# A change to a kernel

A Trainium2 kernel in raw Bass. Each change is traced through the code before it is run; then its result is given, and at the end why.

## The inputs

From the reference program:

~~~python
D_MODEL = 1024
BATCH = 1
SEQ = 512
DEPTH = 1
GLA_HEADS = 4
GLA_DK = D_MODEL // 2
GLA_DV = D_MODEL
GLA_GATE_RANK = 16
GLA_TAU = 16.0
GLA_CHUNK = 64
DSA_HEADS = 8
DSA_HEAD_DIM = 128
DSA_LATENT = 256
IDX_HEADS = 8
IDX_DIM = 64
DSA_TOPK = 256
Q_BLOCK = 128
PEER_HEADS = 8
PEER_NKEYS = 128
PEER_NEXPERTS = PEER_NKEYS * PEER_NKEYS
PEER_DKEY = 256
PEER_TOPK = 16
PEER_TOKEN_BLOCK = 128
NORM_EPS = 1e-6
IN_SIZES = (GLA_DK, GLA_DK, GLA_DV, GLA_DV, GLA_GATE_RANK,
            DSA_HEADS * DSA_HEAD_DIM, DSA_LATENT, IDX_HEADS * IDX_DIM, IDX_DIM, IDX_HEADS,
            D_MODEL, D_MODEL)
IN_TOTAL = sum(IN_SIZES)
DEPTH_2 = 2
N_MIXERS = 2
EXPAND = 2
D_INNER = EXPAND * D_MODEL
POOL_WINDOWS = (2, 4, 8, 16)
N_POOL_GROUPS = len(POOL_WINDOWS)
POOL_GROUP_DIM = D_INNER // N_POOL_GROUPS
SB_HEADS = 16
SB_QK_DIM = 64
SB_V_DIM = D_INNER // SB_HEADS
SB_QK_WIDTH = SB_HEADS * SB_QK_DIM
RMS_EPS = 1e-6
N_POOL_LAYERS = (DEPTH_2 + 1) // 2
N_SB_LAYERS = DEPTH_2 // 2
def setup_inputs(seed=0):
    out = dict(first_inputs(seed))
    for name, value in second_inputs(seed + 1).items():
        if name != "x":
            out[name + "_2"] = value
    return out
def setup_inputs(seed=0):
    import zlib
    import numpy as np
    out = dict(_drawn_inputs(seed))
    spreads = {}
    factors = {'gla_b_gate': 7.435,
     'gla_norm_g': 4.142,
     'dsa_kv_norm_g': 3.523,
     'norm_g_2': 3.241,
     'pool_scale_2': 5.688,
     'norm_f_2': 2.718}
    for name, (base, spread) in spreads.items():
        noise = np.random.default_rng([zlib.crc32(name.encode()), seed]).standard_normal(out[name].shape)
        drawn = base * np.exp(spread * noise) if base else spread * noise
        out[name] = __import__('jax').numpy.asarray(drawn.astype(out[name].dtype))
    for name, factor in factors.items():
        out[name] = (out[name] * factor).astype(out[name].dtype)
    return out
~~~

## The kernel

This version passes the check below. Parts that the changes do not touch are left out, as marked.

~~~python
import concourse.bass as bass
from concourse import mybir
P = 128
F32 = mybir.dt.float32
F32R = mybir.dt.float32r
BF16 = mybir.dt.bfloat16
U32 = mybir.dt.uint32
I32 = mybir.dt.int32
ACT = mybir.ActivationFunctionType
ALU = mybir.AluOpType
AX = mybir.AxisListType
S = 512
TT = S // P
D = 1024
KT = D // P
# ... lines 16 to 18 left out
DH, LAT, IH, IDD, TOPK = 8, 256, 8, 64, 128
PH, NK, PK = 8, 128, 16
ET = 8
NCHUNK = NK // ET
# ... lines 23 to 26 left out
TG = 32
# ... lines 28 to 32 left out
W_L1, W_G, W_ZA, W_A, W_ZB, W_B, W_O = 0, 24, 40, 48, 56, 64, 72
# ... lines 34 to 36 left out
W_V = W_Q + 2 * PH + NK
W_POOL = W_V + NK
W_SB = W_POOL + 64
W_END = W_SB + 64
RAW, SPLIT = 4, 2
# ... lines 42 to 46 left out
              [(256, 256, 128), (896, 384, 128)], [(384, 384, 128)]]
class Steps:
    def __init__(self, sem, *names):
# ... lines 50 to 90 stand in the diff
    def sb(name, shape, dt, kb):
        return nc.alloc_sbuf_tensor_at(name, shape, dt, offset=base + int(kb * 1024))
    xT = sb("xT", [P, KT, S], F32, 0)
    ah = sb("ah", [P, KT, S], F32R, 16)
    al = sb("al", [P, KT, S], F32R, 32)
    raw = [sb(f"raw{i}", [P, D], F32, 48 + 4 * i) for i in range(RAW)]
    wh = [sb(f"wh{i}", [P, D], F32R, 64 + 4 * i) for i in range(SPLIT)]
    wl = [sb(f"wl{i}", [P, D], F32R, 72 + 4 * i) for i in range(SPLIT)]
# ... lines 99 to 157 left out
    score = sb("score", [P, S], F32, 190)
# ... lines 159 to 163 left out
    bh = sb("bh", [P, KT, S], F32R, 137)
    bl = sb("bl", [P, KT, S], F32R, 153)
    qlat = sb("qlat", [P, 2, S], F32, 169)
# ... lines 167 to 172 left out
    rowstat = sb("rowstat", [P, 3, DH * TT], F32, 196.5)
# ... lines 174 to 185 left out
    bexp = sb("bexp", [P, TT, PK], F32, 109.5)
    bsum = sb("bsum", [P, TT], F32, 109.75)
# ... lines 188 to 194 stand in the diff
    hotb = sb("hotb", [P, 8, P], BF16, 149)
    stage = sb("stage", [P, 2, NK, TG], F32, 151)
    act_out = sb("act_out", [P, 4, S], F32, 183)
    act_in = sb("act_in", [P, 2, ET, S], F32, 89)
# ... lines 199 to 201 left out
    gt = sb("gt", [P, 2, S // TG, ET * TG], F32, 141)
# ... lines 203 to 211 left out
    sv = sb("sv", [P, TT, D], F32, 137)
    SW = 1280
# ... lines 214 to 219 left out
    sa = sb("sa", [P, SW], F32, 196)
    slb1 = sb("slb1", [P, SW], F32, 201)
    slb = [slb0, slb1]
    outT = sb("outT", [P, KT, S], F32, 121)
    psum = nc.alloc_psum_tensor("psum", [P, 8, S], F32)
    acc = [psum[:, i, :] for i in range(4)]
    aux = [psum[:, 4 + i, :] for i in range(4)]
    aux3 = psum[:, 4:7, :].rearrange("p a n -> p (a n)")[:, 0:SW]
    acc3 = psum[:, 1:4, :].rearrange("p a n -> p (a n)")[:, 0:SW]
    gate_table = nc.dram_tensor("gate_table", (S // TG, P, NK * TG), F32, kind="Internal").ap()
    act_table = nc.dram_tensor("act_table", (NK, P, S), F32, kind="Internal").ap()
    sem = nc.alloc_semaphore
# ... lines 232 to 236 left out
    weights_split = sem("weights_split")
    split_step = sem("split_step")
    tile_done = sem("tile_done")
    evacuated = sem("evacuated")
# ... lines 241 to 248 left out
    nxn_done, nhi_done, nlo_done, nout_done = sem("nxn_done"), sem("nhi_done"), sem("nlo_done"), sem("nout_done")
    out_stored = sem("out_stored")
    GP = Steps(sem("gla_pe"), "gate", "attn", "ket", "kv0", "kv1", "kv2", "kv3", "o", "ms")
    GA = Steps(sem("gla_act"), "abs", "exp", "ln", "eb", "enb", "ekd", "ket", "sq0", "sq1", "std")
    GD = Steps(sem("gla_dve"), "min", "logalpha", "cumsum", "dif", "qd", "ki", "ke", "attn",
               *[f"s{c}" for c in range(1, 8)], "rstd", "og0", "og1", "y0", "y1")
    CP = Steps(sem("ckv_pe"), "ms", "iw", "ckvn")
# ... lines 256 to 265 left out
    y_step, y_hi, y_lo = sem("y_step"), sem("y_hi"), sem("y_lo")
# ... lines 267 to 270 left out
    sT_mm, sT_step = sem("slotT_mm"), sem("slotT_step")
    HOT = Steps(sem("hot_step"), "key1", "key2", "gates")
    table_mm, table_out = sem("table_mm"), sem("table_out")
    table_stored = [sem("table_stored0"), sem("table_stored1")]
    act_stored = [sem(f"act_stored{j}") for j in range(4)]
    chunk_here = [sem("chunk_here0"), sem("chunk_here1")]
# ... lines 277 to 279 left out
    SB = {name: sem("sb_" + name) for name in ("qk", "cum", "o",
                                               "abs", "exp", "ln", "hi", "a", "yhi",
                                               "lb", "lo", "mask", "losplit", "sum", "amask", "y", "ylo")}
# ... lines 283 to 291 left out
    for half in range(2):
# ... lines 293 to 302 left out
        def load(table, first, count, w, width=D):
# ... lines 304 to 315 left out
        for name, first, w, end in lin_segments[1:]:
# ... lines 317 to 324 left out
        for half in range(2):
# ... lines 326 to 329 left out
        for half in range(2):
# ... lines 331 to 334 left out
    def _(pool):
        steps = [
# ... lines 337 to 351 left out
        for ins in (
# ... lines 353 to 356 left out
            pool.affine_select(out=block_causal[:, :], in_=block_causal[:, :], compare_op=ALU.is_ge, fill=0.0,
                               base=0, pattern=[[1, P]], channel_multiplier=-1),
# ... lines 359 to 369 left out
        def split(w, j, g, width, first=False):
            s = j % SPLIT
            pool.wait_ge(raw_here[j], 16 * (g + 1))
            if not first:
                pool.wait_ge(tile_done, w - SPLIT + 1)
            pool.tensor_tensor(wh[s][:, 0:width], raw[j][:, 0:width], zero[:, 0:1].broadcast_to([P, width]),
                               ALU.add).then_inc(split_step, 1)
            pool.wait_ge(split_step, w + 1)
            pool.tensor_tensor(wl[s][:, 0:width], raw[j][:, 0:width], wh[s][:, 0:width].bitcast(F32),
                               ALU.subtract).then_inc(weights_split, 1)
        for j in range(RAW):
            split(j, j, 0, D, first=j < SPLIT)
        for w, count, width in [(RAW, W_POOL + 16 - RAW, D), (W_POOL + 16, 8, D // 2), (W_POOL + 24, 24, D),
                                (W_POOL + 48, 8, D // 2), (W_POOL + 56, W_END - W_POOL - 56, D)]:
            with pool.Fori(0, count // RAW) as g:
# ... lines 385 to 387 left out
    def _(pe):
        def products(out, whi, wlo, ahi, alo, start, stop):
# ... lines 390 to 406 stand in the diff
                    lin(w + 4 * g + j, j, hi, lo)
            groups(pe, count // 4, four)
        def lin_tokens(w, turns, hi, lo):
            def turn(g):
                for j in range(4):
                    pe.wait_ge(weights_split, w + 4 * g + j + 1)
                    if j == 0:
                        pe.wait_ge(evacuated, w + 4 * g)
                    s = j % SPLIT
                    for kk in range(2):
                        k = 2 * j + kk
                        cols = slice(S * kk, S * kk + S)
                        for t in range(TT):
                            tok = slice(P * t, P * t + P)
                            first, last = k == 0, k == KT - 1
                            pe.matmul(acc[t], hi[:, k, tok], wh[s][:, cols], start=first, stop=False,
                                      skip_group_check=True)
                            pe.matmul(acc[t], lo[:, k, tok], wh[s][:, cols], start=False, stop=False,
                                      skip_group_check=True)
                            mm = pe.matmul(acc[t], hi[:, k, tok], wl[s][:, cols], start=False, stop=last,
                                           skip_group_check=True)
                    mm.then_inc(tile_done, 1)
            groups(pe, turns, turn)
        def norm(o):
            for k in range(KT):
                pe.wait_ge(nsq_done, KT * o + k + 1)
                pe.matmul(aux[0], ones[:, :], nsq[:, k % 2, :], start=k == 0, stop=k == KT - 1)\
# ... lines 434 to 442 stand in the diff
        pe.wait_ge(small_here, NSMALL)
        for item in SEQ_G:
            kind = item[0]
            if kind == "ckv":
# ... lines 447 to 454 left out
                for t in range(TT):
                    for c in range(2):
                        mm = pe.transpose(psum[:, 5 + t // 2, LAT * (t % 2) + P * c:LAT * (t % 2) + P * c + P],
# ... lines 458 to 465 stand in the diff
                    pe.wait_ge(GD.sem, GD.at(h - 1, "og1"))
                else:
# ... lines 468 to 470 left out
            elif kind == "attn":
# ... lines 472 to 484 left out
            elif kind == "kv":
                h, t = item[1:]
                if t == 0:
                    pe.wait_ge(GA.sem, GA.at(h, "ket"))
                    pe.wait_ge(GD.sem, GD.at(h, "attn"))
# ... lines 490 to 498 left out
            elif kind == "o":
                h = item[1]
                pe.wait_ge(GD.sem, GD.at(h, "s7"))
                for v in range(2):
# ... lines 503 to 508 left out
                    for c in range(1, 8):
                        tok = slice(CH * c, CH * c + CH)
# ... lines 511 to 516 stand in the diff
                mm.then_inc(GP.sem, 1)
            elif kind == "idx":
                tt, h = item[1:]
# ... lines 520 to 522 left out
                else:
                    pe.wait_ge(evacuated, W_G)
                    pe.wait_ge(CD.sem, CD.at(0, "iw"))
                rows = slice(IDD * (h % 2), IDD * (h % 2) + IDD)
                pe.matmul(aux[3][:, 0:P * (tt + 1)], iq[rows, h // 2, P * tt:P * tt + P],
                          ik[rows, 0:P * (tt + 1)], start=True, stop=True).then_inc(idx_mm, 1)
# ... lines 529 to 541 stand in the diff
                if h >= 2:
                    pe.wait_ge(DA_v, h - 1)
                elif h == 0:
                    pe.wait_ge(GA.sem, GA.at(GH - 1, "std"))
                    pe.wait_ge(idx_relu, 3 * IH)
                    pe.wait_ge(evacuated, W_ZA)
# ... lines 548 to 550 left out
            elif kind == "score":
# ... lines 552 to 572 left out
            elif kind == "out":
                h = item[1]
                pe.wait_ge(pT_out, TT * (h + 1))
                if h + 1 < DH:
                    pe.wait_ge(DA_q, h + 2)
                for c in range(2):
                    for b in range(TT):
# ... lines 580 to 585 stand in the diff
                mm.then_inc(DP_v, 1)
# ... lines 587 to 600 stand in the diff
                    pe.wait_ge(sel, NSEL * (h - 2) + 24)
                for t in range(TT):
                    mm = pe.matmul(aux[2 * (h % 2) + side][:, P * t:P * t + P], pq[:, h % 2, side, P * t:P * t + P],
                                   keys[:, side, :], start=True, stop=True)
                mm.then_inc(ps_mm, 1)
            for t in range(3, 2 + UH):
                lin(w + t, t % 4, ah, al)
        lin_loop(W_U, 4, ah, al)
        pe.wait_ge(sel, NSEL * PH)
        for part in range(3):
            for t in range(TT):
                mm = pe.transpose(aux[part][:, P * t:P * t + P], slots[:, part, t, :], ident[:, :])
            mm.then_inc(sT_mm, 1)
        lin_loop(W_U + 4, 4, ah, al)
# ... lines 615 to 632 left out
        def experts(g, first=False, last=False):
            for e in range(2 * ET):
                v = W_V + 2 * ET * g + e
                pe.wait_ge(weights_split, v + 1)
                if first and e == 0:
                    pe.wait_ge(evacuated, W_V)
                    pe.wait_ge(table_out, S // 4)
                pe.wait_ge(e_lo, 2 * ET * g + e + 1)
                for d in range(KT):
                    cols = slice(P * d, P * d + P)
                    mm = products(psum[:, (d + 4) % 8, :], wh[e % 2][:, cols], wl[e % 2][:, cols], eh[:, e % 4, :],
                                  el[:, e % 4, :], first and e == 0, last and e == 2 * ET - 1)
                mm.then_inc(tile_done, 1)
        experts(0, first=True)
        with pe.Fori(1, NCHUNK // 2 - 1) as g:
            experts(g)
# ... lines 649 to 658 stand in the diff
                lin(w + 16 + n, n % 4, ch, cl, k0=n // 4 * 4, kt=4)
# ... lines 660 to 666 stand in the diff
            q, k = sqk[rows, hd // 2, :], sqk[rows, 4 + hd // 2, :]
            if i:
                pe.wait_ge(SB["lo"], i)
            for b in range(TT):
                for at, c0, n in SB_REGIONS[b]:
                    mm = pe.matmul(aux3[:, at:at + n], k[:, P * b:P * b + P], q[:, c0:c0 + n],
                                   start=True, stop=True, skip_group_check=True)
# ... lines 674 to 683 stand in the diff
                    scores(i + 1)
                pe.wait_ge(SB["losplit"], i + 1)
                if i:
                    pe.wait_ge(SB["sum"], i)
# ... lines 688 to 700 left out
                mm.then_inc(SB["cum"], 1)
                pe.wait_ge(weights_split, w + 16 + hd + 1)
                pe.wait_ge(evacuated, w + 16 + hd)
                s = hd % SPLIT
                for kk in range(KT):
                    cols = slice(P * kk, P * kk + P)
                    mm = products(acc[0], wh[s][:, cols], wl[s][:, cols], ah[:, kk, :], al[:, kk, :],
                                  kk == 0, kk == KT - 1)
                mm.then_inc(tile_done, 1)
                pe.wait_ge(SB["amask"], i + 1)
# ... lines 711 to 721 left out
    def _(act):
        def evac(w, j, dst, func=ACT.Copy, done=None, scale=1.0):
            act.wait_ge(tile_done, w + 1 if done is None else done)
            act.activation(dst, acc[j], func, scale=scale).then_inc(evacuated, 1)
        def evac_loop(w, count, dst, func=ACT.Copy, scale=1.0):
# ... lines 727 to 735 left out
        def evac_tokens(w, turns, dst):
            for g in range(turns):
                for j in range(4):
                    evac(w, j, dst[:, j, S * g:S * g + S], done=w + 4 * g + 4)
        def norm(o, ready, base, split=None, shift=None, per=1):
            for k in range(KT):
                act.wait_ge(ready, base if ready is xin_here else base + per * (k + 1))
# ... lines 743 to 749 left out
            if split is not None:
                for k in range(KT):
                    act.wait_ge(nxn_done, KT * split + k + 1)
                    act.activation(ah[:, k, :], nxn[:, k % 2, :], ACT.Identity,
                                   bias=zero[:, 0:1] if shift is None else shift[:, k:k + 1]).then_inc(nhi_done, 1)
# ... lines 755 to 772 left out
        for item in SEQ_G:
            kind = item[0]
            if kind == "ckv":
                act.wait_ge(evacuated, 4)
                for k in range(2):
                    act.activation(gt1[:, k, :], ckv[:, k, :], ACT.Square).then_inc(CA.sem, 1)
                act.wait_ge(CP.sem, CP.at(0, "ms"))
                act.activation(nstd[:, :], aux[0], ACT.Sqrt, scale=1.0 / LAT, bias=eps[:, :]).then_inc(CA.sem, 1)
                act.wait_ge(CP.sem, CP.at(0, "ckvn"))
                for b in range(2):
# ... lines 783 to 790 stand in the diff
                    act.wait_ge(GD.sem, GD.at(h, "ke"))
                    evac(w, w % 4, qk[:, 2 * h + r - 2, :])
            elif kind == "prep":
# ... lines 794 to 808 left out
            elif kind == "attn":
# ... lines 810 to 812 left out
            elif kind == "o":
                h = item[1]
# ... lines 815 to 820 stand in the diff
                tt, h = item[1:]
                i = (tt - 1) * IH + h
# ... lines 823 to 833 left out
        for item in SEQ_D:
            kind = item[0]
            if kind == "ga":
# ... lines 837 to 844 stand in the diff
                h = item[1]
                act.wait_ge(DP_q, h + 1)
                for c in range(2):
                    ins = act.activation(qlat[:, c, :], aux[2 + c], ACT.Copy)
                ins.then_inc(DA_q, 1)
            elif kind == "score":
# ... lines 851 to 858 left out
            elif kind == "out":
                h = item[1]
                act.wait_ge(DP_o, h + 1)
# ... lines 862 to 867 stand in the diff
                    load_head(h + 2)
        act.wait_ge(evacuated, W_ZB)
        act.wait_ge(DA_v, DH)
        for n in range(KT):
            act.activation(bh[:, n, :], qk[:, n, :], ACT.Copy).then_inc(db_hi, 1)
        evac_loop(W_ZB, 8, zb, ACT.Sigmoid)
        for n in range(KT):
            act.wait_ge(y_step, n + 1)
            act.activation(ah[:, n, :], gr[:, n, :], ACT.Copy).then_inc(y_hi, 1)
        norm(1, evacuated, W_O, split=1, shift=shift2)
        def gelu(w, bank, u, j, turn, first=False):
            if not first:
                act.wait_ge(act_stored[j], 16 * turn)
            evac(w, bank, act_out[:, j, :], ACT.Gelu)
            act.wait_ge(evacuated, w + 1)
            act.dma_start(item_of(act_table, u), act_out[:, j, :]).then_inc(act_stored[j], 16)
        for h in range(PH):
            for side in range(2):
                w = W_Q + (2 + UH) * h + side
                if h == 0 and side == 0:
                    act.wait_ge(evacuated, W_Q)
                if h >= 2:
                    act.wait_ge(ps_mm, 2 * (h - 2) + side + 1)
                evac(w, w % 4, pq[:, h % 2, side, :])
            for t in range(UH):
                u = UH * h + t
                gelu(W_Q + (2 + UH) * h + 2 + t, (2 + t) % 4, u, u % 4, u // 4, first=u < 4)
                if t == UH - 2:
                    act.wait_ge(sel, NSEL * h + SEL_SHIFTED)
                    act.activation(bexp[:, :, :], bexp[:, :, :], ACT.Exp).then_inc(sel_exp, 1)
# ... lines 898 to 903 stand in the diff
                half = b // 4
                for q in (2 * b, 2 * b + 1):
                    act.wait_ge(table_mm, 16 * g + q + 1)
                    if q % 8 == 0 and not first:
# ... lines 908 to 910 left out
                if b % 4 == 3:
                    act.wait_ge(table_out, 16 * g + 2 * b + 2)
                    act.dma_start(item_of(gate_table, 2 * g + half),
                                  stage[:, half, :, :].rearrange("p b t -> p (b t)")).then_inc(table_stored[half], 16)
# ... lines 915 to 934 stand in the diff
                for e in range(ET * half, ET * half + ET):
                    i = 2 * ET * g + e
                    act.wait_ge(e_mul, i + 1)
                    act.wait_ge(tile_done, W_V + i - 3)
                    act.activation(eh[:, e % 4, :], act_m[:, e % 2, :], ACT.Copy).then_inc(e_hi, 1)
                if first and half == 0:
# ... lines 941 to 947 stand in the diff
        experts(NCHUNK // 2 - 1, last=True)
        norm(2, evacuated, W_V, per=NK // KT)
        norm(3, nout_done, 0, split=2)
        for half in range(2):
            w = W_POOL + 32 * half
            act.wait_ge(evacuated, w)
# ... lines 954 to 962 left out
            for n in range(8):
                act.wait_ge(evacuated, w + 17 + n)
                act.activation(dh[:, n, :], um[:, n % 2, :], ACT.Copy).then_inc(pw_hi, 1)
        norm(4, evacuated, W_SB - 8, split=3)
        for half in range(2):
            w = W_SB + 32 * half
# ... lines 969 to 977 stand in the diff
                    if n:
                        act.wait_ge(SB["lb"], n)
# ... lines 980 to 984 left out
                if hd >= 0:
                    act.wait_ge(SB["sum"], i + 1)
                    if i:
                        act.wait_ge(SB["o"], i)
                    act.activation(sa[:, :], slb[i % 2][:, :], ACT.Exp).then_inc(SB["a"], 1)
                    evac(w + 16 + hd, 0, zs[:, hd, :], ACT.Silu)
                if hd < 7:
                    act.wait_ge(SB["mask"], n + 1)
                    if n:
                        act.wait_ge(SB["cum"], n)
                    act.activation(slh[:, :], slo[:, :], ACT.Copy).then_inc(SB["hi"], 1)
                if hd >= 0:
                    act.wait_ge(SB["y"], i + 1)
                    act.activation(ch[:, hd, :], sy[:, :], ACT.Copy).then_inc(SB["yhi"], 1)
# ... lines 999 to 1004 left out
    def _(dve):
        def tt(out, a, b, op):
            return dve.tensor_tensor(out, a, b, op)
        def stt(out, a, s, b, op0, op1):
            return dve.scalar_tensor_tensor(out=out, in0=a, scalar=s, in1=b, op0=op0, op1=op1)
        def norm(o, gain, split=None, shift=None, dst=None, out=0):
# ... lines 1011 to 1013 left out
            for k in range(KT + 1):
# ... lines 1015 to 1019 left out
                if k < KT:
                    if k >= 2:
                        dve.wait_ge(nlo_done, KT * split + k - 1)
                    stt(nxn[:, k % 2, :], xT[:, k, :], gain[:, k:k + 1], nrs[:, :], ALU.mult, ALU.mult)\
                        .then_inc(nxn_done, 1)
                if k:
                    dve.wait_ge(nhi_done, KT * split + k)
                    stt(al[:, k - 1, :], nxn[:, (k - 1) % 2, :], zero[:, 0:1] if shift is None else shift[:, k - 1:k],
                        ah[:, k - 1, :].bitcast(F32), ALU.add, ALU.subtract).then_inc(nlo_done, 1)
# ... lines 1029 to 1031 left out
        def modulate(tile, n):
            dve.tensor_tensor_reduce(out=tile, in0=tile, in1=cb[:, :], scale=1.0, scalar=0.0, op0=ALU.mult,
                                     op1=ALU.add, accum_out=ada_sum[:, n:n + 1]).then_inc(ada_used, 1)
        def modulation(a, z, turn):
            dve.wait_ge(ada_used, z)
            tt(ada[:, a:z], ada_sum[:, a:z], VEC["b_ada"][:, a:z], ALU.add).then_inc(ada_done, 1)
# ... lines 1038 to 1057 left out
        stt(gs[:, 1, :], scale2, 1.0, VEC["norm2_g"], ALU.add, ALU.mult).then_inc(const_vec, 1)
# ... lines 1059 to 1063 left out
        for item in SEQ_G:
            kind = item[0]
            if kind == "ckv":
# ... lines 1067 to 1073 left out
                dve.tensor_scalar(iwn[:, :, :], aux[3].rearrange("p (t n) -> p t n", t=TT)[:, :, 32:32 + IH],
                                  IH ** -0.5, None, ALU.mult).then_inc(CD.sem, 1)
# ... lines 1076 to 1078 left out
                dve.wait_ge(evacuated, W_G)
            elif kind == "prep":
# ... lines 1081 to 1084 left out
                dve.tensor_scalar(m, aux[0], VEC["gla_b_gate"][:, h:h + 1], 0.0, ALU.add, ALU.min).then_inc(GD.sem, 1)
# ... lines 1086 to 1089 left out
                dve.tensor_tensor_scan(gb[:, :], chunk_start[:, :], m, 0.0, ALU.mult, ALU.add).then_inc(GD.sem, 1)
# ... lines 1091 to 1095 left out
                stt(gqd[:, :], qk[:, 2 * h, :], GDK ** -0.5, geb[:, :], ALU.mult, ALU.mult).then_inc(GD.sem, 1)
                dve.wait_ge(GA.sem, GA.at(h, "enb"))
                tt(gki[:, :], gki[:, :], qk[:, 2 * h + 1, :], ALU.mult).then_inc(GD.sem, 1)
                dve.wait_ge(GA.sem, GA.at(h, "ekd"))
                tt(gke[:, :], gke[:, :], qk[:, 2 * h + 1, :], ALU.mult).then_inc(GD.sem, 1)
            elif kind == "attn":
                h = item[1]
                dve.wait_ge(GP.sem, GP.at(h, "attn"))
                dve.copy_predicated(gat[:, :, :], block_causal[:, :].bitcast(U32).unsqueeze(1).broadcast_to([P, TT, P]),
                                    aux[1].rearrange("p (t n) -> p t n", t=TT)).then_inc(GD.sem, 1)
            elif kind == "kv":
                h, t = item[1:]
                dve.wait_ge(GP.sem, GP.at(h, f"kv{t}"))
                for c in range(2 * t, min(2 * t + 2, 7)):
                    new = aux[2 - c % 2][:, 0:GDV]
                    if c == 0:
                        dve.tensor_copy(gst[:, 0, :], new).then_inc(GD.sem, 1)
                    else:
# ... lines 1114 to 1120 stand in the diff
                dve.wait_ge(GD.sem, GD.at(h, "rstd"))
                dve.wait_ge(evacuated, W_G + 4 * h + 2)
                for v in range(2):
                    stt(gt1[:, v, :], aux[1 - v], VEC["gla_norm_g"][:, 2 * h + v:2 * h + v + 1], gke[:, :],
                        ALU.mult, ALU.mult).then_inc(GD.sem, 1)
                for v in range(2):
                    dve.wait_ge(GD.sem, GD.at(h, f"og{v}"))
                    tt(gr[:, 2 * h + v, :], gr[:, 2 * h + v, :], gt1[:, v, :], ALU.mult).then_inc(GD.sem, 1)
            elif kind == "idx":
# ... lines 1130 to 1145 left out
            elif kind == "top":
                n = P * (item[1] + 1)
                chain(dve.max(m8[:, :], score[:, 0:n]))
                chain(dve.match_replace(score[:, 0:n], m8[:, :], score[:, 0:n], TAKEN))
            elif kind == "mask":
# ... lines 1151 to 1154 left out
                else:
                    chain(dve.tensor_scalar(maskneg[:, t, 0:n], score[:, 0:n], -1e38, NEG, ALU.is_ge, ALU.mult))
                chain(dve.copy_predicated(maskneg[:, t, P * t:P * t + P], strict[:, :].bitcast(U32), neg[:, :]))
        for item in SEQ_D:
            kind = item[0]
            if kind == "ga":
                n = item[1]
# ... lines 1162 to 1169 stand in the diff
                    dve.wait_ge(tile_done, w + 1)
                    tt(gr[:, n, :], acc[w % 4], gr[:, n, :], ALU.mult).then_inc(evacuated, 1)
            elif kind == "score":
# ... lines 1173 to 1177 left out
                stt(tneg[:, 0:n], relpos[:, 384 - P * t:384 - P * t + n], 2.0 ** -(h + 1), maskneg[:, t, 0:n],
                    ALU.mult, ALU.add).then_inc(DD.sem, 1)
# ... lines 1180 to 1198 left out
        for n in range(KT):
            dve.wait_ge(db_hi, n + 1)
            tt(bl[:, n, :], qk[:, n, :], bh[:, n, :].bitcast(F32), ALU.subtract).then_inc(db_lo, 1)
        dve.wait_ge(evacuated, W_B)
        for n in range(KT + 1):
            if n < KT:
                w = W_B + n
                dve.wait_ge(tile_done, w + 1)
                tt(zb[:, n, :], acc[w % 4], zb[:, n, :], ALU.mult).then_inc(evacuated, 1)
                dve.wait_ge(evacuated, w + 1)
                tt(gr[:, n, :], gr[:, n, :], zb[:, n, :], ALU.add).then_inc(y_step, 1)
            if n:
                dve.wait_ge(y_hi, n)
                tt(al[:, n - 1, :], gr[:, n - 1, :], ah[:, n - 1, :].bitcast(F32), ALU.subtract).then_inc(y_lo, 1)
        for n in range(KT):
            w = W_O + n
            dve.wait_ge(tile_done, w + 1)
            stt(xT[:, n, :], acc[w % 4], gate1[:, n:n + 1], xT[:, n, :], ALU.mult, ALU.add).then_inc(evacuated, 1)
        norm(1, gs[:, 1, :], split=1, shift=shift2)
        for h in range(PH):
# ... lines 1219 to 1225 left out
            scores = [psum[:, 4 + 2 * (h % 2) + side, :] for side in range(2)]
# ... lines 1227 to 1288 left out
        for part in range(2):
# ... lines 1290 to 1293 left out
        for part in range(2):
# ... lines 1295 to 1319 left out
        with dve.Fori(0, NCHUNK // 2) as g:
            for half in range(2):
                for e in range(ET):
                    i = 2 * ET * g + ET * half + e
                    if e == 0:
                        dve.wait_ge(chunk_here[half], 32 * g + 32)
                    tt(act_m[:, e % 2, :].rearrange("p (g t) -> p g t", t=TG),
                       act_in[:, half, e, :].rearrange("p (g t) -> p g t", t=TG), gt[:, half, :, TG * e:TG * e + TG],
                       ALU.mult).then_inc(e_mul, 1)
                    dve.wait_ge(e_hi, i + 1)
                    dve.wait_ge(tile_done, W_V + i - 3)
                    tt(el[:, e % 4, :], act_m[:, e % 2, :], eh[:, e % 4, :].bitcast(F32), ALU.subtract)\
                        .then_inc(e_lo, 1)
        dve.wait_ge(tile_done, W_POOL)
        for n in range(KT):
            stt(xT[:, n, :], psum[:, (n + 4) % 8, :], gate2[:, n:n + 1], xT[:, n, :], ALU.mult, ALU.add)\
                .then_inc(evacuated, NK // KT)
        dve.wait_ge(evacuated, W_POOL)
# ... lines 1338 to 1340 left out
        dve.wait_ge(nlo_done, 3 * KT)
# ... lines 1342 to 1345 left out
        for half in range(2):
            w = W_POOL + 32 * half
            for n in range(8):
# ... lines 1349 to 1352 left out
                dve.wait_ge(evacuated, w + n + 1)
# ... lines 1354 to 1362 left out
                tt(m[:, 0:16], src[:, 16:32], inv_count[:, which, :], ALU.mult).then_inc(pl_step, 1)
# ... lines 1364 to 1370 left out
            dve.wait_ge(evacuated, w + 16)
            for n in range(8):
                m = um[:, n % 2, :]
                dve.wait_ge(tile_done, w + 17 + n)
                stt(m, acc[n % 4], VEC["pool_scale"][:, 8 * half + n:8 * half + n + 1], zs[:, n, :], ALU.mult, ALU.mult)\
                    .then_inc(evacuated, 1)
                dve.wait_ge(pw_hi, 8 * half + n + 1)
                tt(dl[:, n, :], m, dh[:, n, :].bitcast(F32), ALU.subtract).then_inc(pw_lo, 1)
            for n in range(8):
                dve.wait_ge(tile_done, w + 25 + n)
                tt(xT[:, n, :], acc[n % 4], xT[:, n, :], ALU.add).then_inc(evacuated, 1)
        norm(4, VEC["norm_g1"], split=3)
        diag = strict[:, :].unsqueeze(1).broadcast_to([P, TT, P])
        for half in range(2):
            w = W_SB + 32 * half
# ... lines 1386 to 1408 stand in the diff
                    tt(square, square, diag, ALU.mult).then_inc(SB["mask"], 1)
                    dve.wait_ge(SB["hi"], n + 1)
                    tt(sll[:, :], slo[:, :], slh[:, :].bitcast(F32), ALU.subtract).then_inc(SB["losplit"], 1)
                if hd >= 0:
                    dve.wait_ge(SB["o"], i + 1)
                    dve.wait_ge(evacuated, w + 16 + hd + 1)
                    tt(sy[:, :], aux[3], zs[:, hd, :], ALU.mult).then_inc(SB["y"], 1)
                    dve.wait_ge(SB["yhi"], i + 1)
                    tt(cl[:, hd, :], sy[:, :], ch[:, hd, :].bitcast(F32), ALU.subtract).then_inc(SB["ylo"], 1)
            for n in range(8):
                dve.wait_ge(tile_done, w + 25 + n)
                tt(xT[:, n, :], acc[n % 4], xT[:, n, :], ALU.add).then_inc(evacuated, 1)
# ... lines 1421 to 1493 left out
~~~

## The check

Each version is built for the chip and then run in the instruction-level simulator with its race detector on. The run must end, and the outputs must be finite and agree with the reference within bounds. A version can fail by a data race, a semaphore race, a deadlock, NaN or inf, wrong values, a read of memory that it has not written, or a refusal by the build. The simulator fills memory that was never written with NaN and refuses most reads of bytes that still belong to an earlier tile. The race detector takes semaphore waits and drains, with what follows from them, as order. Queue order serves between TensorE's matmuls and transposes, except in the row-tile case below; on another engine it does not order a compute instruction's write after an earlier compute instruction's read, whatever the distance. It also counts as data races, when nothing orders them, two engines on one PSUM bank and 32-partition quadrant, reads included; two matmuls from different row tiles of one tiling mode into one bank and quadrant; and two Pool instructions in which different Q7 cores both read or both write the same 16 partitions, the cores being counted from each operand's start partition. A wait on an engine's compute instruction covers its earlier compute instructions. Most reads of SBUF or PSUM bytes last written under another tensor's name are refused, padding included.

## Change 1, to the kernel above

~~~diff
--- before.py
+++ after.py
@@ -50,41 +50,42 @@
         self.sem, self.names = sem, names
     def at(self, turn, name):
         return len(self.names) * turn + self.names.index(name) + 1
+def lin_halves(first, count):
+    return [("lin", w, part) for w in range(first, first + count) for part in range(2)]
 def schedule_gla():
     main = []
     for h in range(GH):
-        w = W_G + 4 * h
-        main += [("prep", h), ("lin", w), ("attn", h), ("lin", w + 1), ("kv", h, 0), ("kv", h, 1), ("lin", w + 2),
-                 ("kv", h, 2), ("kv", h, 3), ("lin", w + 3), ("o", h)]
+        fill = lin_halves(W_G + 4 * h, 4)
+        main += [("prep", h), *fill[0:3], ("attn", h), fill[3], ("kv", h, 0), ("kv", h, 1), fill[4], ("kv", h, 2),
+                 fill[5], ("kv", h, 3), fill[6], ("o", h), fill[7], ("ms", h)]
     side = [("mask", 0)]
     for tt in range(1, TT):
         side += [("idx", tt, h) for h in range(IH)] + [("fill", tt)]
         side += [("top", tt, r) for r in range(TOPK // 8)] + [("mask", tt)]
+    share = [2 if item[0] == "idx" else 1 for item in side]
     out, done = [("ckv",)], 0
     for n, item in enumerate(main):
         out.append(item)
-        upto = len(side) * (n + 1) // len(main)
-        out += side[done:upto]
-        done = upto
+        while done < len(side) and sum(share[:done + 1]) * len(main) <= sum(share) * (n + 1):
+            out.append(side[done])
+            done += 1
     return out
 def schedule_dsa():
-    steps = [("qlat", 0)]
+    fill = lin_halves(W_ZA, 2 * KT)
+    out = [("ga", n) for n in range(KT)] + fill[:2] + [("qlat", 0)]
+    done = 2
     for i in range(DH * TT + 1):
         if i < DH * TT:
-            steps.append(("score", i))
+            out.append(("score", i))
+        if i % TT == TT - 1 and i // TT + 1 < DH:
+            out.append(("qlat", i // TT + 1))
+        if done < len(fill):
+            out.append(fill[done])
+            done += 1
         if i >= 1:
-            steps.append(("pt", i - 1))
+            out.append(("pt", i - 1))
             if i % TT == 0:
-                steps.append(("out", i // TT - 1))
-        if i % TT == TT - 1 and i // TT + 1 < DH:
-            steps.append(("qlat", i // TT + 1))
-    lin = [("lin", w) for w in range(W_ZA, W_A + KT)]
-    out, done = [("ga", n) for n in range(KT)], 0
-    for n, item in enumerate(steps):
-        out.append(item)
-        upto = len(lin) * (n + 1) // len(steps)
-        out += lin[done:upto]
-        done = upto
+                out += [("out", i // TT - 1), ("oval", i // TT - 1)]
     return out
 def build(nc, io):
     base = 16512
@@ -188,7 +189,7 @@
     binv = sb("binv", [P, TT], F32, 109.875)
     onehot = sb("onehot", [P, TT * PK, PK], F32, 110)
     slots = sb("slots", [P, 3, TT, PH * PK], F32, 114)
-    slotT = sb("slotT", [P, 2, S], F32, 120)
+    slotT = sb("slotT", [P, 2, S], F32, 202)
     gp16 = sb("gp16", [P, 3, S], BF16, 124)
     gpart = sb("gpart", [P, 3, S], F32, 127)
     hot = sb("hot", [P, 2, 4, 8, P], BF16, 133)
@@ -390,17 +391,24 @@
             pe.matmul(out, whi, ahi, start=start, stop=False, skip_group_check=True)
             pe.matmul(out, whi, alo, start=False, stop=False, skip_group_check=True)
             return pe.matmul(out, wlo, ahi, start=False, stop=stop, skip_group_check=True)
-        def lin(w, j, hi, lo, k0=0, kt=KT, bank=None, free=True):
-            pe.wait_ge(weights_split, w + 1)
-            if free:
-                pe.wait_ge(evacuated, w - 3)
+        def lin(w, j, hi, lo, k0=0, kt=KT, free=True, part=None, ready=None):
+            if part != 1:
+                pe.wait_ge(weights_split, w + 1)
+                if free:
+                    pe.wait_ge(evacuated, w - 3)
             s = j % SPLIT
-            out = acc[j if bank is None else bank]
-            for k in range(kt):
+            ks = range(kt) if part is None else range(kt // 2 * part, kt // 2 * (part + 1))
+            for k in ks:
+                if ready is not None:
+                    pe.wait_ge(ready[0], ready[1] + k + 1)
                 cols = slice(P * k, P * k + P)
-                mm = products(out, wh[s][:, cols], wl[s][:, cols], hi[:, k0 + k, :], lo[:, k0 + k, :],
+                mm = products(acc[j], wh[s][:, cols], wl[s][:, cols], hi[:, k0 + k, :], lo[:, k0 + k, :],
                               k == 0, k == kt - 1)
-            mm.then_inc(tile_done, 1)
+            if part != 0:
+                mm.then_inc(tile_done, 1)
+        def lin_start(w, hi, lo, sem, base, free=True):
+            for j in range(4):
+                lin(w + j, j, hi, lo, free=free, ready=(sem, base) if j == 0 else None)
         def lin_loop(w, count, hi, lo):
             def four(g):
                 for j in range(4):
@@ -434,9 +442,7 @@
                     .then_inc(nmm_done, 1)
         pe.wait_ge(const_pool, NCONST)
         norm(0)
-        pe.wait_ge(nlo_done, KT)
-        for j in range(4):
-            lin(j, j, ah, al, free=False)
+        lin_start(0, ah, al, nlo_done, 0, free=False)
         lin_loop(4, 8, ah, al)
         lin_tokens(12, 2, ah, al)
         lin_loop(20, 4, ah, al)
@@ -458,8 +464,8 @@
                                           ckv[:, c, P * t:P * t + P], ident[:, :])
                 mm.then_inc(CP.sem, 1)
             elif kind == "lin":
-                w = item[1]
-                lin(w, w % 4, ah, al)
+                w, part = item[1:]
+                lin(w, w % 4, ah, al, part=part)
             elif kind == "prep":
                 h = item[1]
                 if h:
@@ -511,6 +517,8 @@
                         mm = pe.matmul(out[:, tok], gst[:, c - 1, P * v:P * v + P], gqd[:, tok], start=False,
                                        stop=c == 7, skip_group_check=True)
                 mm.then_inc(GP.sem, 1)
+            elif kind == "ms":
+                h = item[1]
                 for v in range(2):
                     pe.wait_ge(GA.sem, GA.at(h, f"sq{v}"))
                     mm = pe.matmul(aux[2], ones[:, :], gt1[:, v, :], start=v == 0, stop=v == 1)
@@ -529,13 +537,13 @@
         for item in SEQ_D:
             kind = item[0]
             if kind == "lin":
-                w = item[1]
+                w, part = item[1:]
                 if w == W_A:
                     pe.wait_ge(ga_lo, KT)
                 if w < W_A:
-                    lin(w, w % 4, ah, al)
+                    lin(w, w % 4, ah, al, part=part)
                 else:
-                    lin(w, w % 4, bh, bl)
+                    lin(w, w % 4, bh, bl, part=part)
             elif kind == "qlat":
                 h = item[1]
                 pe.wait_ge(uk_here[h % 2], 32 * (h // 2 + 1))
@@ -580,6 +588,8 @@
                         mm = pe.matmul(aux[2 + c][:, P * b:S], ckvn[:, b, P * c:P * c + P], pT[:, b, P * b:S],
                                        start=b == 0, stop=b == TT - 1, skip_group_check=True)
                 mm.then_inc(DP_o, 1)
+            elif kind == "oval":
+                h = item[1]
                 pe.wait_ge(DA_o, h + 1)
                 for c in range(2):
                     mm = pe.matmul(aux[2], uv[:, h % 2, c, :], olat[:, c, :], start=c == 0, stop=c == 1)
@@ -587,14 +597,13 @@
         lin_loop(W_ZB, 8, ah, al)
         pe.wait_ge(db_lo, KT)
         lin_loop(W_B, 8, bh, bl)
-        pe.wait_ge(y_lo, KT)
-        lin_loop(W_O, 8, ah, al)
+        lin_start(W_O, ah, al, y_lo, 0)
+        lin_loop(W_O + 4, 4, ah, al)
         norm(1)
-        pe.wait_ge(nlo_done, 2 * KT)
         for h in range(PH):
             w = W_Q + (2 + UH) * h
             for t in range(3):
-                lin(w + t, t, ah, al)
+                lin(w + t, t, ah, al, ready=(nlo_done, KT) if h == t == 0 else None)
             for side in range(2):
                 pe.wait_ge(evacuated, w + side + 1)
                 if h >= 2:
@@ -649,10 +658,10 @@
         experts(NCHUNK // 2 - 1, last=True)
         norm(2)
         norm(3)
-        pe.wait_ge(nlo_done, 3 * KT)
         for half in range(2):
             w = W_POOL + 32 * half
-            lin_loop(w, 16, ah, al)
+            lin_start(w, ah, al, nlo_done, 2 * KT)
+            lin_loop(w + 4, 12, ah, al)
             for n in range(8):
                 if n % 4 == 0:
                     pe.wait_ge(pl_lo, 8 * half + n + 4)
@@ -660,7 +669,6 @@
             pe.wait_ge(pw_lo, 8 * half + 8)
             lin_loop(w + 24, 8, dh, dl)
         norm(4)
-        pe.wait_ge(nlo_done, 4 * KT)
         def scores(i):
             hd = i % 8
             rows = slice(64 * (hd % 2), 64 * (hd % 2) + 64)
@@ -674,10 +682,12 @@
             mm.then_inc(SB["qk"], 1)
         for half in range(2):
             w = W_SB + 32 * half
-            lin_loop(w, 8, ah, al)
+            lin_start(w, ah, al, nlo_done, 3 * KT)
+            lin_loop(w + 4, 4, ah, al)
+            pe.wait_ge(evacuated, w + 8)
+            scores(8 * half)
             lin_tokens(w + 8, 2, ah, al)
             pe.wait_ge(evacuated, w + 16)
-            scores(8 * half)
             for hd in range(8):
                 i = 8 * half + hd
                 if hd < 7:
@@ -783,8 +793,10 @@
                     act.activation(ckvn[:, 2 * b:2 * b + 2, :].rearrange("p a n -> p (a n)"), psum[:, 5 + b, :],
                                    ACT.Copy).then_inc(CA.sem, 1)
             elif kind == "lin":
-                w = item[1]
+                w, part = item[1:]
                 h, r = divmod(w - W_G, 4)
+                if part == 0:
+                    continue
                 if r < 2:
                     evac(w, w % 4, gr[:, 2 * h + r, :], ACT.Silu)
                 else:
@@ -815,6 +827,8 @@
                 act.wait_ge(GP.sem, GP.at(h, "o"))
                 for v in range(2):
                     act.activation(gt1[:, v, :], aux[1 - v], ACT.Square).then_inc(GA.sem, 1)
+            elif kind == "ms":
+                h = item[1]
                 act.wait_ge(GP.sem, GP.at(h, "ms"))
                 act.activation(gke[:, :], aux[2], ACT.Sqrt, scale=1.0 / GDV, bias=eps[:, :]).then_inc(GA.sem, 1)
             elif kind == "idx":
@@ -837,8 +851,8 @@
                 n = item[1]
                 act.activation(bh[:, n, :], gr[:, n, :], ACT.Copy).then_inc(ga_hi, 1)
             elif kind == "lin":
-                w = item[1]
-                if w < W_A:
+                w, part = item[1:]
+                if w < W_A and part:
                     act.wait_ge(ga_lo, w - W_ZA + 1)
                     evac(w, w % 4, gr[:, w - W_ZA, :], ACT.Sigmoid)
             elif kind == "qlat":
@@ -862,6 +876,8 @@
                 for c in range(2):
                     ins = act.activation(olat[:, c, :], aux[2 + c], ACT.Copy)
                 ins.then_inc(DA_o, 1)
+            elif kind == "oval":
+                h = item[1]
                 act.wait_ge(DP_v, h + 1)
                 act.activation(qk[:, h, :], aux[2], ACT.Copy).then_inc(DA_v, 1)
                 if h + 2 < DH:
@@ -898,6 +914,18 @@
         for u in range(PH * UH, PH * UH + 8):
             gelu(W_U + u - PH * UH, u % 4, u, u % 4, u // 4)
         U_TAB = PH * UH + 8
+        def load_acts(half, c):
+            act.dma_start(act_in[:, half, :, :], act_table[bass.ds(ET * c, ET)].rearrange("e p n -> p e n"))\
+                .then_inc(chunk_here[half], 16)
+        def load_gates(half, c):
+            act.dma_start(gt[:, half, :, :],
+                          gate_table.rearrange("g p (c n) -> c p g n", c=NCHUNK)[bass.ds(c, 1)]
+                          .rearrange("a p g n -> p (a g) n")).then_inc(chunk_here[half], 16)
+        act.wait_ge(sT_mm, 3)
+        for j in range(4):
+            act.wait_ge(act_stored[j], 16 * 4)
+        load_acts(0, 0)
+        load_acts(1, 1)
         def table(g, first):
             for b in range(8):
                 gelu(W_TAB + 8 * g + b, b % 4, U_TAB + 8 * g + b, b % 4, U_TAB // 4 + 2 * g + b // 4)
@@ -915,20 +943,12 @@
         table(0, True)
         with act.Fori(1, 8) as g:
             table(g, False)
-        def load_chunk(half, c):
-            act.dma_start(act_in[:, half, :, :], act_table[bass.ds(ET * c, ET)].rearrange("e p n -> p e n"))\
-                .then_inc(chunk_here[half], 16)
-            act.dma_start(gt[:, half, :, :],
-                          gate_table.rearrange("g p (c n) -> c p g n", c=NCHUNK)[bass.ds(c, 1)]
-                          .rearrange("a p g n -> p (a g) n")).then_inc(chunk_here[half], 16)
         for u in range(NK - 8, NK):
-            if u == NK - 2:
+            if u == NK - 4:
                 for half in range(2):
                     act.wait_ge(table_stored[half], 16 * 8)
-                for j in range(4):
-                    act.wait_ge(act_stored[j], 16 * (NK // 4 - 2))
-                load_chunk(0, 0)
-                load_chunk(1, 1)
+                load_gates(0, 0)
+                load_gates(1, 1)
             gelu(W_V - NK + u, u % 4, u, u % 4, u // 4)
         def experts(g, first=False, last=False):
             for half in range(2):
@@ -941,7 +961,8 @@
                     for j in range(4):
                         act.wait_ge(act_stored[j], 16 * NK // 4)
                 if not last:
-                    load_chunk(half, 2 * g + 2 + half)
+                    load_acts(half, 2 * g + 2 + half)
+                    load_gates(half, 2 * g + 2 + half)
         experts(0, first=True)
         with act.Fori(1, NCHUNK // 2 - 1) as g:
             experts(g)
@@ -969,9 +990,10 @@
             act.wait_ge(evacuated, w)
             evac_loop(w, 4, sqk, scale=0.125)
             evac_loop(w + 4, 4, sqk[:, 4:8, :])
-            evac_tokens(w + 8, 2, sv)
             for hd in range(-1, 8):
                 i = 8 * half + hd
+                if hd == 0:
+                    evac_tokens(w + 8, 2, sv)
                 if hd < 7:
                     n = i + 1
                     act.wait_ge(SB["qk"], n + 1)
@@ -1114,7 +1136,7 @@
                         dve.wait_ge(GD.sem, GD.at(h, f"s{c}"))
                         stt(gst[:, c, :], gst[:, c - 1, :], geb[:, CH * c + CH - 1:CH * c + CH], new,
                             ALU.mult, ALU.add).then_inc(GD.sem, 1)
-            elif kind == "o":
+            elif kind == "ms":
                 h = item[1]
                 dve.wait_ge(GA.sem, GA.at(h, "std"))
                 dve.reciprocal(gke[:, :], gke[:, :]).then_inc(GD.sem, 1)
@@ -1162,8 +1184,8 @@
                 dve.wait_ge(ga_hi, n + 1)
                 tt(bl[:, n, :], gr[:, n, :], bh[:, n, :].bitcast(F32), ALU.subtract).then_inc(ga_lo, 1)
             elif kind == "lin":
-                w = item[1]
-                if w >= W_A:
+                w, part = item[1:]
+                if w >= W_A and part:
                     n = w - W_A
                     if n == 0:
                         dve.wait_ge(evacuated, W_A)
@@ -1386,23 +1408,23 @@
             for hd in range(-1, 8):
                 i = 8 * half + hd
                 n = i + 1
+                if hd >= 0:
+                    dve.wait_ge(SB["cum"], i + 1)
+                    tt(slb[i % 2][:, :], acc3, slb[i % 2][:, :], ALU.add).then_inc(SB["sum"], 1)
                 if hd < 7:
                     dve.wait_ge(SB["ln"], n + 1)
                     if n >= 2:
                         dve.wait_ge(SB["a"], n - 1)
                     stt(slb[n % 2][:, :], aux3, 0.0, st[:, :], ALU.min, ALU.subtract).then_inc(SB["lb"], 1)
                 if hd >= 0:
-                    dve.wait_ge(SB["cum"], i + 1)
-                    tt(slb[i % 2][:, :], acc3, slb[i % 2][:, :], ALU.add).then_inc(SB["sum"], 1)
+                    dve.wait_ge(SB["a"], i + 1)
+                    square = sa[:, 0:S].rearrange("p (b n) -> p b n", n=P)
+                    tt(square, square, diag, ALU.mult).then_inc(SB["amask"], 1)
                 if hd < 7:
                     dve.wait_ge(SB["lb"], n + 1)
                     if n:
                         dve.wait_ge(SB["losplit"], n)
                     tt(slo[:, :], slb[n % 2][:, :], aux3, ALU.subtract).then_inc(SB["lo"], 1)
-                if hd >= 0:
-                    dve.wait_ge(SB["a"], i + 1)
-                    square = sa[:, 0:S].rearrange("p (b n) -> p b n", n=P)
-                    tt(square, square, diag, ALU.mult).then_inc(SB["amask"], 1)
                 if hd < 7:
                     dve.wait_ge(SB["lo"], n + 1)
                     square = slo[:, 0:S].rearrange("p (b n) -> p b n", n=P)
~~~

### Trace

1. Hunks in order.
- Schedules: `lin_halves` splits tiles in two; new items `("ms", h)` and `("oval", h)`; qlat moves ahead of pt; side work is spread by weight.
- `slotT` moves from 120 to 202.
- `lin` loses `bank`, gains `part` and `ready`; `lin_start` is new.
- PE: blanket waits on `nlo_done` and `y_lo` become per-k waits; SB `scores(8 * half)` moves before `lin_tokens`.
- ACT: `load_chunk` splits into `load_acts` (early) and `load_gates`; `evac_tokens` moves to hd == 0.
- DVE: "o" becomes "ms"; in SB, sum precedes lb and amask precedes lo.

2. Half tiles. Part 0 runs k = 0..3 with start at k == 0; part 1 runs k = 4..7 with stop at 7 and `mm.then_inc(tile_done, 1)`. Can Pool overwrite wh[s] between them? `pool.wait_ge(tile_done, w - SPLIT + 1)` needs the part 1 increment, so no. Can a matmul in between clear the bits of acc[j]? PSUM page: a `first_mm` clears only its own bank and quadrants. The printed items between (attn, kv, o, idx, qlat, out, oval) use aux, banks 4-7.

3. GLA order for h = 0, w = 24: prep, (24,0), (24,1), (25,0), attn, (25,1), kv0, kv1, (26,0), kv2, (26,1), kv3, (27,0), o, (27,1), ms. Is there a wait pointing forward in the list? PE part 0 of tile w waits `evacuated, w - 3`; ACT supplies it at part 1 of tile w-4, earlier. ACT part 1 of 26 waits GD "ke", which is in prep. PE ms waits GA "sq0"/"sq1", in ACT's o. ACT ms waits GP "ms"; DVE ms waits GA "std". DVE also waits `evacuated, W_G + 4 * h + 2` = 26, tiles 24 and 25, both earlier. All backward.

4. Does o's result survive until ms? aux[0] and aux[1] are next written by prep h+1 or attn h+1, and the printed PE wait `GD.at(h - 1, "og1")` precedes prep. gt1 is squared by ACT, read by PE's ms, and rewritten by DVE only after std. The step order in GP, GA and GD is unchanged.

5. Side distribution: at n = len(main)-1 the test becomes `sum(share[:done+1]) <= sum(share)`, true for every item, so nothing is dropped. All engines walk one list, and idx comes after ckv.

6. DSA list: ga 0..7, (40,0), (40,1), qlat 0, then i = 0: score 0, (41,0); i = 1: score 1, (41,1), pt 0; i = 3: score 3, qlat 1, a fill, pt 2; i = 4: score 4, fill, pt 3, out 0, oval 0. Fill has 32 entries; 2 plus i = 0..29 consume them. ACT tile 40 waits `ga_lo` 1, given in the ga items. PE tile 48 waits `ga_lo, KT`; DVE's first W_A item waits `evacuated, 48`, given by ACT earlier in the list.

7. qlat(h+1) now precedes pt(4h+2). Could ACT overwrite the single qlat buffer too early? It still follows score(4h+3) on PE, and ACT waits DP_q of the later matmul, which covers earlier ones. aux[2], aux[3]: qlat(2) waits `DA_v, 1`, so oval(0) was evacuated, at i = 4, earlier than i = 7. Out h waits `DA_q, h + 2`. The bank used by pt lies in omitted lines 552-572; nothing printed puts it in aux[2] or aux[3]. Out and oval stay adjacent, so they issue as before, with `load_head(h + 2)` using its own h.

8. Per-k readiness. DVE's norm increments nlo_done to `KT * split + k + 1`. Bases: first norm 0; norm(1) split 1, base 8; norm(3) split 2, base 2*KT = 16; norm(4) split 3, base 3*KT = 24. Each k waits base + k + 1, and by k = 7 the whole vector is ready, so tiles j = 1..3 need no wait. In the second half the waits are met already. nlo(k) follows the ah[k] write through nhi_done, so both operands are covered.

9. W_O: tile 72 waits `evacuated, 69`, i.e. tile 68, the last user of bank 0. Then k waits `y_lo` k+1. DVE's later iterations need tiles 69..71, which PE finished before. No cycle, and DVE reads banks 1-3 while PE writes bank 0. `lin_loop(W_O + 4, 4, ...)` is one turn, a form already present at `lin_loop(20, 4, ...)`.

10. slotT: [P,2,512] F32 is 4 KiB, 202-206. End: 16512 + 206*1024 = 227456, below 229376. Printed neighbours are sa and slb1, used only in the SB stage. Other tiles near there are in omitted lines.

11. Early `load_acts`. act_in is 2*8*512*4 = 32 KiB, 89-121, over bexp, onehot and slots. `act.wait_ge(sT_mm, 3)` covers PE's slot transposes, and PE had waited `sel, NSEL * PH`, which covers DVE's selection work. The old slotT at 120 would have been hit; it has moved. gp16 (124), gpart, hot, hotb and stage lie above 121. Is the source ready? Rows 0..15 are four stores per j; the wait is 64 on each. Gelu turn 4 waits 64 itself before issuing a fifth store, so no later store can fill the count.

12. `load_gates` writes gt 141-173 over hot, hotb and stage. It waits both `table_stored` at 128: eight stores per half, all sixteen gate_table rows. Those stores follow the table matmuls that read hot. chunk_here gets 16 + 16 per chunk, and DVE waits 32*g + 32, the full sum of both DMAs, as the DMA page demands. Chunks 2 and up follow the full `act_stored` wait.

13. SB start. scores(0) waits `evacuated, w + 8`, so all sqk tiles exist; for half 1, i = 8 waits `lo` 8. It writes banks 4-6 while lin_tokens writes banks 0-3. ACT at hd = -1 runs abs, exp, ln and hi for n = 0, with DVE's lb, lo and mask; none needs PE beyond qk 1. ACT then evacuates tokens, PE passes `evacuated, w + 16`, and scores(1) gives qk 2. lin_tokens' second turn waits `evacuated, w + 12`, given by the first evacuation turn. No cycle.

14. DVE at i = 0: sum waits cum 1; PE's cum needs losplit 1 from hd = -1. lb(1) waits ln 2, which ACT computes before its sum wait. amask waits a 1, which needs sum 1. Middle, i = 3: lb(4) writes slb[0] after `a` 3, i.e. exp of head 2 has read it. sum(3) writes slb[1], which lo(3) read; PE's scores(4) waits lo 4 before cum(3). PE's o waits amask; ACT's next hi waits mask. Last, i = 7: sum, amask, y and ylo only. Closed.

15. Removed `bank`: the printed calls do not pass it; calls in lines 615-632 are not visible.

16. Nothing printed fails. The riskiest new access is the early DMA into act_in over slots, closed by `act.wait_ge(sT_mm, 3)`. What remains is the hidden occupant of 202-206 and pt's bank. The forecast is a pass.

Verdict before the run: it passes the check (chance of passing: 82 in 100).

### Result

The version passed the check.

## Why change 1 passed

A near version failed with a data race:

~~~text
RaceCondition: Single-core race (core 0)
WRITE(act_in_143) without proper synchronization with prior op READ(slotT_136) which is DVE instruction #1180, but this WRITE is only synchronized with DVE instructions through #1171. The current op is SDMA packets on HWDGE queue of Activation (qActDynamicHW) engines 0,1,2,3,4,5,6,7,8,9,10,11,12,13,14,15 (#93 on engine 0).
Prior Instruction I-15712 : DVE TensorTensor wait:S[slotT_step]>=8 out=[dt.bfloat16@hot_139_set:[[8192, 128], [1, 1024]]] in=[dt.bfloat16@iota_row_68_set:[[128, 128], [0, 8], [1, 128]], dt.float32@slotT_136_set:[[1024, 128], [1, 8], [0, 128]]] op=AluOpType.is_equal  update:S[hot_step]++1
[cut]
~~~

From that version to this one:

~~~diff
--- before.py
+++ after.py
@@ -190,5 +190,5 @@
     onehot = sb("onehot", [P, TT * PK, PK], F32, 110)
     slots = sb("slots", [P, 3, TT, PH * PK], F32, 114)
-    slotT = sb("slotT", [P, 2, S], F32, 120)
+    slotT = sb("slotT", [P, 2, S], F32, 202)
     gp16 = sb("gp16", [P, 3, S], BF16, 124)
     gpart = sb("gpart", [P, 3, S], F32, 127)
~~~

The place most likely to break is the earlier `load_acts(0, 0)` and `load_acts(1, 1)`, issued before the gate tables are built. `act_in` holds 32 KiB from 89, so it ends at 121. At its old offset of 120, `slotT` shares the KiB 120 to 121 with it, the tail of `act_in` half 1. The line that keeps this version right is `slotT = sb("slotT", [P, 2, S], F32, 202)`.

The near version differs only in that offset. Its message names WRITE(act_in_143) against READ(slotT_136), DVE instruction #1180, a TensorTensor that builds `hot`, while the write is ordered only through #1171. `act.wait_ge(sT_mm, 3)` orders the DMA after the slot transposes on PE, which read `slots`. It does not wait for the later DVE work that reads `slotT`. By the printed offsets the write is likely that of `load_acts(1, 1)`.

The deciding rule is the checker's: a DMA's write needs order, from waits or drains with what follows from them, after another engine's earlier read of the same bytes. The DMA page agrees that any needed wait happens on the issuing sequencer, before dispatch. At 202 to 206 the printed overlap is `slb1`, used only in the much later SB stage.

The trace in hindsight. Step 11 decided it: "The old slotT at 120 would have been hit; it has moved". Step 16 names `act_in` over `slots` and the `sT_mm` wait as the riskiest access and its closer. That wait does protect `slots`, but the near run shows it does not protect `slotT`, where the offset closes the risk.

Step 4 is false in "gt1 is squared by ACT": the code squares `aux[1 - v]` and writes the result into `gt1`. Its conclusion stands.

Steps 7 and 10 left doubts on omitted lines: pt's bank and other tiles at 202 to 206. The pass settles both for the simulator, not for the chip. Step 15's `bank` calls in hidden lines are settled too, since the build succeeded.

To carry over. When a DMA prefetch is moved earlier, list every buffer whose bytes its destination covers, add up the ends, and find for each the last reader on every engine. A wait on the last reader of one such buffer does not cover the later readers of another.
